# A change to a kernel

A Trainium2 kernel in raw Bass. Each change is traced through the code before it is run; then its result is given, and at the end why.

## The inputs

From the reference program:

~~~python
D_MODEL = 1024
BATCH = 1
SEQ = 512
DEPTH = 2
CTX_LEN = 256
GRID_W = 64
HEAD_DIM = 64
ROPE_BASE = 10000.0
EPS = 1e-6
NEG_INF = -1e30
GDN_HEADS = D_MODEL // 128
GDN_DIM = 64
GDN_CHUNK = 64
SHORT_CONV = 3
DIFF_HEADS = D_MODEL // 256
DIFF_DIM = 64
DIFF_VDIM = 2 * DIFF_DIM
Q_BLOCK = 128
SWA_HEADS = D_MODEL // 128
SWA_KV_HEADS = 2
SWA_GROUP = SWA_HEADS // SWA_KV_HEADS
SWA_WINDOW = 128
SWA_BLOCK = 128
HY_CH = D_MODEL // 2
HY_ORDER = 2
HY_BANDS = 16
HY_EMB = 1 + 2 * HY_BANDS
HY_HID = 64
HY_MIN_DECAY = math.log(1e-2) / 1.5
HY_MAX_DECAY = math.log(1e-2) / 0.3
D_FF = ((8 * D_MODEL // 3 + 127) // 128) * 128
FFN_CONV = 3
N_MOD = 6
AB_SPLITS = (3 * GDN_HEADS * GDN_DIM, GDN_HEADS * GDN_DIM, 2 * GDN_HEADS, 2 * GDN_HEADS,
             DIFF_HEADS * 2 * DIFF_DIM, DIFF_HEADS * 2 * DIFF_DIM, DIFF_HEADS * DIFF_VDIM)
AB_OUT = GDN_HEADS * GDN_DIM + DIFF_HEADS * DIFF_VDIM
CD_OUT = SWA_HEADS * HEAD_DIM + HY_CH
~~~

The reference program's inputs, by name, type and shape:

~~~text
x: float32 [1, 512, 1024]
c: float32 [1, 1024]
ctx: float32 [1, 256, 1024]
c_ctx: float32 [1024]
w_mod: float32 [2, 1024, 6144]
b_mod: float32 [2, 6144]
norm_g: float32 [2, 4, 1024]
ffn_w_up: float32 [2, 1024, 5632]
ffn_conv: float32 [2, 3, 5632]
ffn_w_down: float32 [2, 2816, 1024]
ab_w_in: float32 [1, 1024, 3616]
ab_w_out: float32 [1, 1024, 1024]
gdn_conv: float32 [1, 3, 1536]
gdn_a_log: float32 [1, 2, 8]
gdn_dt_bias: float32 [1, 2, 8]
gdn_norm_g: float32 [1, 64]
diff_lambda: float32 [1, 4, 64]
diff_norm_g: float32 [1, 128]
cd_w_in: float32 [1, 1024, 2304]
cd_w_out: float32 [1, 1024, 1024]
swa_sink: float32 [1, 8]
hy_conv: float32 [1, 3, 1536]
hy_w1: float32 [1, 33, 64]
hy_b1: float32 [1, 64]
hy_w2: float32 [1, 64, 64]
hy_b2: float32 [1, 64]
hy_w3: float32 [1, 64, 2048]
hy_freq: float32 [1, 2, 64]
hy_bias: float32 [1, 2, 512]
~~~

## The kernel

This version passes the check below. Parts that the changes do not touch are left out, as marked.

~~~python
import math
from contextlib import ExitStack
import numpy as np
import concourse.bass as bass
from concourse import mybir
F32 = mybir.dt.float32
ALU = mybir.AluOpType
ACT = mybir.ActivationFunctionType
AX = mybir.AxisListType
D = 1024
KT = D // 128
N_X, N_Z = 512, 256
N_ALL = N_X + N_Z
TX, TZ = N_X // 128, N_Z // 128
TT = TX + TZ
D_FF = 2816
FT = D_FF // 128
EPS = 1e-6
HEAD = 64
# ... lines 20 to 23 left out
CX, CZ = N_X // CHUNK, N_Z // CHUNK
# ... lines 25 to 64 left out
    both = lambda a: np.tile(a, (2, 1))
# ... lines 66 to 107 left out
        self.ps = ctx.enter_context(nc.psum_tensor("banks", [128, 8, 512], F32))
# ... lines 109 to 117 left out
        self.stat = self.room(256)
# ... lines 119 to 121 left out
        self.small = self.room(12 * 96 + 16)
# ... lines 123 to 166 left out
    def link(ins):
        count[0] += 1
        ins.then_inc(sem, 1)
        eng.wait_ge(sem, count[0])
# ... lines 171 to 179 left out
    def sem(name):
        c.spent.append(c.nc.alloc_semaphore(f"{name}_{n}"))
        return c.spent[-1]
# ... lines 183 to 185 left out
def load_inputs(c):
    nc, a = c.nc, c.a
    st, sem = stage(c)
# ... lines 189 to 198 left out
    with st, nc.Block() as block:
        table_in, rows_in, x_in, z_in = sem("table_in"), sem("rows_in"), sem("x_in"), sem("z_in")
        turned, columns = sem("turned"), sem("columns")
# ... lines 202 to 221 left out
        def _(pe):
            pe.wait_ge(table_in, 16)
            pe.wait_ge(rows_in, 16 * n_rows)
            for j, n in enumerate(sizes):
                last = nc.tensor.transpose(c.ps[:, j, 0:n], rows[0:n, j, :], c.tab["ident"][0:n, 0:n])
                last.then_inc(turned, 1)
        @block.vector
        def _(dve):
            for j, n in enumerate(sizes):
                dve.wait_ge(turned, j + 1)
# ... lines 232 to 249 left out
        self.mod, self.bias = c.arena[:, o:o + 1536], c.arena[:, o + 1536:o + 3072]
# ... lines 251 to 280 left out
    st, sem = stage(c)
# ... lines 282 to 305 left out
def spread_modulation(c, l):
    nc = c.nc
    st, sem = stage(c)
# ... lines 309 to 311 left out
    with st, nc.Block() as block:
        gate_rows, turned, columns = sem("gate_rows"), sem("turned"), sem("columns")
        gate, spread_dve, spread_act, act_chain = sem("gate"), sem("spread_dve"), sem("spread_act"), sem("act_chain")
        @block.tensor
        def _(pe):
# ... lines 317 to 323 left out
            last.then_inc(turned, 1)
# ... lines 325 to 338 left out
        def _(dve):
# ... lines 340 to 344 left out
            dve.wait_ge(turned, 1)
# ... lines 346 to 361 left out
        def _(act):
            link = chain(act, act_chain)
            if l == 0:
                for t in range(TT):
                    link(nc.scalar.activation(c.arena[:, 0:D], token_tile(c, t), ACT.Square,
                                              accum_out=norm_squares(c)[:, t:t + 1]))
            for n in range(4):
                w, r = n // 2, n % 2
                act.wait_ge(gate, n + 1)
                for g in range(2, 4):
                    nc.scalar.activation(c.gates[:, w, r, 256 * g:256 * g + 256],
                                         c.ps[:, 4 * (n % 2) + g, 0:256], ACT.Copy).then_inc(spread_act, 1)
# ... lines 374 to 377 left out
def norm_to_features(c, m, tiles):
    nc = c.nc
    st, sem = stage(c)
    y = c.arena[:, D:3 * D].rearrange("p (b d) -> p b d", b=2)
    rstd = c.stat[:, 0:TT]
    ht = ht_view(c)
    with st, nc.Block() as block:
        act_chain, stats, scaled = sem("act_chain"), sem("stats"), sem("scaled")
        turned, act_out, dve_out = sem("turned"), sem("act_out"), sem("dve_out")
        @block.scalar
        def _(act):
# ... lines 389 to 391 left out
            nc.scalar.activation(rstd[:, 0:n], rstd[:, 0:n], ACT.Exp, scale=-0.5).then_inc(stats, 1)
            for t in tiles:
                act.wait_ge(turned, 2 * t + 1)
                r = int(t >= TX)
                for k in range(4):
                    nc.scalar.activation(ht[:, k, t * 128:(t + 1) * 128], c.ps[:, (t % 4) * 2, k * 128:(k + 1) * 128],
                                         ACT.Identity, scale=c.coef[:, m, 0, r, k:k + 1],
                                         bias=c.coef[:, m, 1, r, k:k + 1]).then_inc(act_out, 1)
        @block.vector
        def _(dve):
            dve.wait_ge(stats, 1)
            for i in range(len(tiles) + 1):
                if i < len(tiles):
                    if i >= 2:
                        dve.wait_ge(turned, 2 * (i - 1))
                    nc.vector.tensor_scalar(y[:, i % 2, :], token_tile(c, tiles[i]), rstd[:, i:i + 1], None,
                                            ALU.mult).then_inc(scaled, 1)
                if i:
                    t = tiles[i - 1]
                    r = int(t >= TX)
                    dve.wait_ge(turned, 2 * i)
# ... lines 413 to 418 left out
        def _(pe):
            for t in tiles:
# ... lines 421 to 424 left out
                for k in range(KT):
                    last = nc.tensor.transpose(c.ps[:, (t % 4) * 2 + k // 4, (k % 4) * 128:(k % 4 + 1) * 128],
                                               y[:, t % 2, k * 128:(k + 1) * 128], c.tab["ident"])
                    if k % 4 == 3:
                        last.then_inc(turned, 1)
# ... lines 430 to 435 left out
        both = chunks(w)
# ... lines 437 to 456 left out
def project_features(c, name, n_tiles, dst, kind, z=N_Z, taps=None, cols=256, ahead=RING):
    nc = c.nc
    st, sem = stage(c)
# ... lines 460 to 467 left out
    with st, nc.Block() as block:
        product, drained, done, last_out = sem("product"), sem("drained"), sem("done"), sem("last_out")
        rotated, dve_chain = sem("rotated"), sem("dve_chain")
# ... lines 471 to 501 left out
        def _(act):
# ... lines 503 to 505 left out
            for n in range(n_tiles):
                act.wait_ge(product, n + 1)
                px, pz = c.ps[:, 2 * (n % slots), :], c.ps[:, 2 * (n % slots) + 1, 0:z]
                if kind == "rope":
                    if n >= 2:
                        act.wait_ge(done, n - 1)
                    nc.scalar.activation(raw[:, n % 2, :], px, ACT.Copy).then_inc(drained, 1)
                elif conv:
                    nc.scalar.activation(dst[:, n, 0:N_X], px, ACT.Identity, scale=taps(1, n)).then_inc(drained, 1)
                else:
                    nc.scalar.activation(dst[:, n, 0:N_X], px, ACT.Silu if kind == "silu" else ACT.Copy)\
                        .then_inc(drained, 1)
                if z:
                    if conv:
                        nc.scalar.activation(dst[:, n, N_X:N_X + z], pz, ACT.Identity,
                                             scale=taps(1, n)).then_inc(drained, 1)
                    else:
                        nc.scalar.activation(dst[:, n, N_X:N_X + z], pz, ACT.Silu if kind == "silu" else ACT.Copy)\
# ... lines 524 to 529 left out
        def _(dve):
            link = chain(dve, dve_chain)
            for n in range(n_tiles):
# ... lines 533 to 539 left out
                elif conv:
# ... lines 541 to 543 left out
def convolve(c, link, y, px, pz, z, tap):
    v = c.nc.vector
    parts = [(y[:, 0:N_X], px, N_X)] + ([(y[:, N_X:N_X + z], pz, z)] if z else [])
    for out, src, n in parts:
        step = v.scalar_tensor_tensor(out[:, 1:n], src[:, 0:n - 1], tap(0), out[:, 1:n], ALU.mult, ALU.add)
        if n == parts[-1][2]:
            link(step)
    for out, src, n in parts:
        step = v.scalar_tensor_tensor(out[:, 0:n - 1], src[:, 1:n], tap(2), out[:, 0:n - 1], ALU.mult, ALU.add)
    return step
def project_tokens(c, name, src, k_tiles, loads_per, cols, tiles, dst, mod_layer=None, squares=False):
    nc = c.nc
    st, sem = stage(c)
# ... lines 557 to 561 left out
    units = [(j, t) for j in range(n_chunks) for t in tiles]
    m = Modulation(c, mod_layer)
    assert not side or m.LOADS == len(units) // 2
    with st, nc.Block() as block:
        product, act_out, dve_out = sem("product"), sem("act_out"), sem("dve_out")
        mod_in, mod_used, mod_drained, rows_in = sem("mod_in"), sem("mod_used"), sem("mod_drained"), sem("rows_in")
        act_chain = sem("act_chain")
# ... lines 569 to 600 left out
        def _(act):
            link = chain(act, act_chain)
            junk = c.small[:, 512:512 + cols]
            if side:
                m.load_rows(act, rows_in)
            def square(n):
                j, t = units[n]
                act.wait_ge(dve_out if n % 2 else act_out, n // 2 + 1)
                link(nc.scalar.activation(junk, dst(t, j), ACT.Square,
                                          accum_out=branch_squares(c, n_chunks)[:, t, j:j + 1]))
            for n, (j, t) in enumerate(units):
                if n % 2 == 0:
                    act.wait_ge(product, n + 1)
                    nc.scalar.activation(dst(t, j), c.ps[:, n % n_banks, 0:cols], ACT.Copy).then_inc(act_out, 1)
# ... lines 615 to 628 left out
                    dve.wait_ge(mod_used, 4 * (part + 1))
                    m.drain(part, 6 + part % 2).then_inc(mod_drained, 1)
def outc(c):
    return c.arena[:, 0:KT * N_ALL].rearrange("p (k t) -> p k t", k=KT)
def diff_buffers(c):
    o = KT * N_ALL
    qk = c.arena[:, o:o + 8 * N_ALL].rearrange("p (k t) -> p k t", k=8)
    v = c.arena[:, o + 8 * N_ALL:o + 8 * N_ALL + TT * 512].rearrange("p (t e) -> p t e", t=TT)
    return qk, v, o + 8 * N_ALL + TT * 512
def lambda_value(c):
    nc, a = c.nc, c.a
    st, sem = stage(c)
    lam = c.small[:, 0:256].rearrange("p (u d) -> p u d", u=4)
    prod = c.small[:, 256:384].rearrange("p (u d) -> p u d", u=2)
    dots = c.stat[:, 200:202]
    with st, nc.Block() as block:
        rows_in, multiplied, summed, exps, link_sem = (sem(n) for n in ("rows_in", "multiplied", "summed", "exps", "link"))
        @block.sync
        def _(sp):
            sp.dma_start(lam, a["diff_lambda"][0].partition_broadcast(128)).then_inc(rows_in, 16)
            sp.dma_start(c.stat[:, 204:205], a["diff_norm_g"][0].unsqueeze(1)).then_inc(rows_in, 16)
        @block.vector
        def _(dve):
            link = chain(dve, link_sem)
            dve.wait_ge(rows_in, 32)
            link(nc.vector.tensor_tensor(prod, lam[:, 0:4:2, :], lam[:, 1:4:2, :], ALU.mult))
            nc.vector.tensor_reduce(dots, prod, AX.X, ALU.add).then_inc(summed, 1)
            dve.wait_ge(exps, 1)
            link(nc.vector.tensor_tensor(c.stat[:, 203:204], dots[:, 1:2], dots[:, 0:1], ALU.subtract))
            link(nc.vector.tensor_scalar(c.stat[:, 203:204], c.stat[:, 203:204], -LAM_INIT, None, ALU.add))
            link(nc.vector.tensor_scalar(c.stat[:, 204:205], c.stat[:, 204:205], 1.0 - LAM_INIT, None, ALU.mult))
        @block.scalar
        def _(act):
            act.wait_ge(summed, 1)
            nc.scalar.activation(dots, dots, ACT.Exp).then_inc(exps, 1)
def diff_attention(c):
    nc = c.nc
    st, sem = stage(c)
    qk, v, o = diff_buffers(c)
    out = outc(c)
    prob = c.arena[:, o:o + 6 * N_ALL].rearrange("p (b s m) -> p b s m", b=3, s=2)
    o += 6 * N_ALL
# ... lines 671 to 705 stand in the diff
                    pe.wait_ge(turned_sb, u)
                for m in keys(u):
                    last = nc.tensor.transpose(turn[:, m * 128:(m + 1) * 128],
                                               prob[:, u % 3, 0, m * 128:(m + 1) * 128], c.tab["ident"])
                last.then_inc(turned_ps, 1)
            def values(u):
                pe.wait_ge(turned_sb, u + 1)
                if u >= 2:
# ... lines 714 to 729 stand in the diff
                pe.wait_ge(normed, h + 1)
                if h >= 2:
                    pe.wait_ge(written, h - 1)
                for t in range(TT):
                    last = nc.tensor.transpose(flat[:, (h % 2) * 1024 + t * 128:(h % 2) * 1024 + (t + 1) * 128],
                                               by_unit[:, h * TT + t, :], c.tab["ident"])
                last.then_inc(back, 1)
        @block.scalar
        def _(act):
            link = chain(act, act_chain)
            def exps(u, s):
                first = units[u][2]
# ... lines 742 to 753 stand in the diff
                    if u >= 2:
                        act.wait_ge(valued, u - 1)
# ... lines 756 to 772 stand in the diff
                                     scale=c.stat[:, 204:205]).then_inc(written, 1)
        @block.vector
        def _(dve):
# ... lines 776 to 805 stand in the diff
                                        .to_broadcast([128, TT, 128]), ALU.mult).then_inc(normed, 1)
def gdn_buffers(c):
    o = KT * N_ALL
    qkv = c.arena[:, o:o + 12 * N_ALL].rearrange("p (k t) -> p k t", k=12)
    gate = c.arena[:, o + 12 * N_ALL:o + 16 * N_ALL].rearrange("p (k t) -> p k t", k=4)
    return qkv, gate, o + 16 * N_ALL
SMALL = ("g", "beta", "gc", "exp_gc", "exp_tail", "exp_last", "beta_exp_gc", "work")
def small(c, name):
    i = SMALL.index(name)
    return c.small[:, 96 * i:96 * i + 96]
def chunk_of(step, direction):
    if step < CZ:
        return N_X + CHUNK * (step if direction == 0 else CZ - 1 - step)
    return CHUNK * (step - CZ if direction == 0 else CX - 1 - (step - CZ))
def gdn_gates(c):
    nc, a = c.nc, c.a
    st, sem = stage(c)
    lo, _ = c.range_of["gdn_gates"]
    ht = ht_view(c)
    ba = gdn_buffers(c)[1][0:32, 0, :]
    raw = c.arena[:, c.arena_size - 192:].rearrange("p (s v) -> p s v", v=8)
    va = c.arena[:, c.arena_size - 400:c.arena_size - 384]
    rates = va[:, 0:16].rearrange("p (v s) -> p v s", v=2)
    by_head = c.arena[:, c.arena_size - 384:c.arena_size - 352].rearrange("p (i s) -> p i s", i=2)
    s24 = lambda n: small(c, n).rearrange("p (s v) -> p s v", v=4)
    by_dir = lambda ap, d: ap.rearrange("p (s u v) -> p s u v", u=2, v=4)[:, :, d, :]
    with st, nc.Block() as block:
        consts_in, product, drained, picked, summed = (sem(n) for n in ("consts_in", "product", "drained", "picked", "summed"))
        act_step, dve_step, rates_in = sem("act_step"), sem("dve_step"), sem("rates_in")
        @block.sync
        def _(sp):
            for i, name in enumerate(("gdn_a_log", "gdn_dt_bias")):
                sp.dma_start(by_head[:, i, :], a[name][0].rearrange("u h -> (u h)").partition_broadcast(128))\
                    .then_inc(consts_in, 16)
            c.issue(sp, "gdn_gates", lambda j: (product, 1))
        @block.tensor
        def _(pe):
            c.arrived(pe, lo)
            w = c.slot(lo, KT, 32)
            for x, n, bank in ((0, N_X, 0), (N_X, N_Z, 1)):
                for k in range(KT):
# ... lines 847 to 859 left out
            for r in range(2):
                nc.tensor.matmul(c.ps[:, 3 + r, 0:48], c.tab["tri2"][:, r * 128:(r + 1) * 128], by_dir(small(c, "g"), r),
                                 start=True, stop=True)
            nc.tensor.matmul(c.ps[:, 5, 0:96], c.tab["heads"], small(c, "g"), start=True, stop=True).then_inc(summed, 1)
        @block.vector
        def _(dve):
# ... lines 866 to 873 left out
            for hh in range(2):
                half = slice(64 * hh, 64 * hh + 64)
# ... lines 876 to 886 left out
            link(v.reciprocal(s24("beta"), s24("beta")))
# ... lines 888 to 890 left out
            g4 = small(c, "g").rearrange("p (s u v) -> p s u v", u=2, v=4)
# ... lines 892 to 894 left out
            for r in range(2):
                link(v.tensor_copy(by_dir(small(c, "gc"), r), c.ps[:, 3 + r, 0:48].rearrange("p (s v) -> p s v", v=4)))
            link(v.tensor_copy(small(c, "exp_last"), c.ps[:, 5, 0:96]))
            link(v.tensor_tensor(small(c, "exp_tail"), small(c, "exp_last"), small(c, "gc"), ALU.subtract))
            dve.wait_ge(act_step, 7)
            link(v.tensor_tensor(small(c, "beta_exp_gc"), small(c, "beta"), small(c, "exp_gc"), ALU.mult))
        @block.scalar
        def _(act):
            link = chain(act, act_step)
            act.wait_ge(dve_step, 1)
            link(nc.scalar.activation(s24("beta"), raw[:, :, 0:4], ACT.Exp, scale=-1.0))
            act.wait_ge(dve_step, 4)
            link(nc.scalar.activation(s24("work"), s24("work"), ACT.Exp))
            link(nc.scalar.activation(rates[:, 0, :], rates[:, 0, :], ACT.Exp))
            link(nc.scalar.activation(s24("work"), s24("work"), ACT.Ln, bias=1.0))
            act.wait_ge(dve_step, 14)
            nc.scalar.activation(small(c, "exp_gc"), small(c, "gc"), ACT.Exp).then_inc(act_step, 1)
            nc.scalar.activation(small(c, "exp_last"), small(c, "exp_last"), ACT.Exp).then_inc(act_step, 1)
            nc.scalar.activation(small(c, "exp_tail"), small(c, "exp_tail"), ACT.Exp).then_inc(act_step, 1)
def head_norm(c, buf, tiles, n_sum, extra, finish, sq, root):
    nc = c.nc
    st, sem = stage(c)
    sq, root = (ap.rearrange("p (b t) -> p b t", t=N_ALL) for ap in (sq, root))
    flat = c.ps.rearrange("p b n -> p (b n)")
    with st, nc.Block() as block:
        squared, summed, logged, rooted, dve_chain = \
            (sem(n) for n in ("squared", "summed", "logged", "rooted", "dve_chain"))
# ... lines 922 to 932 left out
        def _(act):
            def square(n):
                if n < len(tiles):
                    if n >= 2:
                        act.wait_ge(summed, n - 1)
                    nc.scalar.activation(sq[:, n % 2, :], buf[:, tiles[n], :], ACT.Square).then_inc(squared, 1)
            square(0)
            for n in range(len(tiles)):
                square(n + 1)
                act.wait_ge(summed, n + 1)
                nc.scalar.activation(root[:, n, :], flat[:, (n % 4) * 1024:(n % 4) * 1024 + N_ALL],
                                     ACT.Ln, bias=EPS, scale=1.0 / n_sum).then_inc(logged, 1)
            for n in range(len(tiles)):
                act.wait_ge(logged, n + 1)
                nc.scalar.activation(root[:, n, :], root[:, n, :], ACT.Exp, bias=extra(n),
                                     scale=-0.5).then_inc(rooted, 1)
        @block.vector
        def _(dve):
            link = chain(dve, dve_chain)
            for n in range(len(tiles)):
                dve.wait_ge(rooted, n + 1)
# ... lines 954 to 965 left out
def chunk_products(c):
    nc = c.nc
    st, sem = stage(c)
# ... lines 969 to 971 left out
    bank = lambda g, what: c.ps[:, 4 * (g % 2) + what, :]
    groups = N_ALL // 128
    q_and_k = qkv.rearrange("p (u k) t -> p k u t", u=3)[:, :, 0:2]
    def place(copy, g, what, cross):
        for chunk in range(2):
            hh = 1 - chunk if cross else chunk
            t = slice(128 * g + 64 * chunk, 128 * g + 64 * chunk + 64)
            src = bank(g, what)[64 * chunk:64 * chunk + 64, :].rearrange("p (v h e) -> p v h e", v=4, h=2)[:, :, hh]
            last = copy((k_rows, v)[what][64 * hh:64 * hh + 64, :, t], src)
        return last
    with st, nc.Block() as block:
        turned, multiplied, dve_drained, act_drained = (sem(n) for n in ("turned", "multiplied", "dve_drained", "act_drained"))
        @block.tensor
        def _(pe):
            for g in range(groups):
# ... lines 987 to 992 left out
                last.then_inc(turned, 1)
                for half in range(2):
                    t = slice(128 * g + 64 * half, 128 * g + 64 * half + 64)
                    for p in range(4):
                        for hh in range(2):
                            pa = slice(64 * hh, 64 * hh + 64)
# ... lines 999 to 1003 left out
        def _(act):
            for g in range(groups):
                act.wait_ge(turned, g + 1)
                copy = lambda dst, src: nc.scalar.activation(dst, src, ACT.Copy)
                place(copy, g, 0, False)
                place(copy, g, 1, False).then_inc(act_drained, 1)
        @block.vector
        def _(dve):
            for g in range(groups):
                dve.wait_ge(act_drained, g + 1)
                place(nc.vector.tensor_copy, g, 0, True)
                place(nc.vector.tensor_copy, g, 1, True)
                dve.wait_ge(multiplied, g + 1)
                for half in range(2):
                    t = slice(128 * g + 64 * half, 128 * g + 64 * half + 64)
# ... lines 1019 to 1024 left out
class DeltaBuffers:
    def __init__(self, c):
        qkv, _, o = gdn_buffers(c)
        x, z = (ap.rearrange("p t d -> p (t d)") for ap in (c.x, c.z))
        cut = lambda ap, at: [ap[:, i:i + 512] for i in range(at, ap.shape[1] - 511, 512)]
        pool = cut(c.arena, o + 4 * N_ALL) + cut(c.ring, 4 * N_ALL) + [c.tab["cos"], c.tab["sin"]] + idle_tables(c)
        pool += cut(x, 0) + cut(z, 0)
        take = lambda n: [pool.pop() for _ in range(n)]
        self.q, self.k, self.v = (qkv[:, 4 * i:4 * i + 4, :] for i in range(3))
        self.kd, self.Y, self.S, self.T, self.X, self.D = (take(2) for _ in range(6))
        self.A, self.E, self.qd = (take(4) for _ in range(3))
        self.g_tri, self.kept, self.r, self.k_tail = take(4)
        self.v_new = self.r
def delta_rule(c):
    nc = c.nc
    st, sem = stage(c)
# ... lines 1041 to 1047 left out
    rows = lambda name, s: small(c, name)[:, 8 * s:8 * s + 8].unsqueeze(2).to_broadcast([128, 8, 64])
    rows_r = lambda name, s, r: small(c, name)[:, 8 * s + 4 * r:8 * s + 4 * r + 4].unsqueeze(2).to_broadcast([128, 4, 64])
# ... lines 1050 to 1054 left out
    halves = (slice(0, 64), slice(64, 128))
    NL = len(LEVELS)
    PE_STEPS, DVE_STEPS = 2 + 2 * NL, 2 + 3 * NL
    first = lambda s: s < CZ // 2 or CZ <= s < CZ + CX // 2
    GR, LEVEL, REC, OUT = 0, (1, 2), (3, 4), 5
    blocks = [(p, pa, slice(64 * p, 64 * p + 64)) for p in range(4) for pa in halves]
    both = [(pa, slice(64 * n, 64 * n + 64)) for n in range(8) for pa in halves]
    pair = lambda b: (2 * b, 2 * b + 1) if 0 <= b < STEPS // 2 else None
    with st, nc.Block() as block:
# ... lines 1064 to 1067 left out
        qk_ready, inverse, out_ps, out_added = (sem(n) for n in ("qk_ready", "inverse", "out_ps", "out_added"))
        level_ps, level_sb, less_eye, of_four = ([sem(f"{n}{i}") for i in range(2)]
                                                 for n in ("level_ps", "level_sb", "less_eye", "of_four"))
        state, v_ready, kept = (sem(n) for n in ("state", "v_ready", "kept"))
# ... lines 1072 to 1074 left out
        def _(pe):
# ... lines 1076 to 1107 left out
            def new_values(s):
                pe.wait_ge(inverse, s + 1)
# ... lines 1110 to 1187 left out
        def _(act):
            f = nc.scalar.activation
            def row_decay(s):
# ... lines 1191 to 1193 left out
                f(m.qd[s % 4], c.ps[:, GR, :], ACT.Exp).then_inc(decays_q, 1)
            def decay(s):
                f(m.E[s % 4], m.E[s % 4], ACT.Abs).then_inc(abs_done, 1)
                act.wait_ge(abs_done, s + 1)
                f(m.E[s % 4], m.E[s % 4], ACT.Exp, scale=-1.0).then_inc(decays, 1)
            def inverse_of_four(s):
                act.wait_ge(level_ps[s % 2], PE_STEPS * (s // 2) + 2)
                f(m.D[s % 2], c.ps[:, LEVEL[s % 2], :], ACT.Copy).then_inc(of_four[s % 2], 1)
            def values(s):
                for r in range(2):
                    act.wait_ge(v_ps[r], s + 1)
                f(m.v_new.rearrange("p (u n) -> p u n", u=2), c.ps[:, REC[0]:REC[1] + 1, 0:256], ACT.Copy).then_inc(v_ready, 1)
# ... lines 1206 to 1230 left out
        def _(pool):
# ... lines 1232 to 1242 left out
            def below_four(s):
# ... lines 1244 to 1246 left out
                tt(four(m.X[s % 2]), four(m.A[s % 4]), mask(0), ALU.mult).then_inc(n_ready, 1)
            def from_eye(s):
                pool.wait_ge(n_ready, s + 1)
                if s >= 2:
                    pool.wait_ge(inverse, s - 1)
                tt(eight(m.D[s % 2]), eye, eight(m.X[s % 2]), ALU.subtract).then_inc(less_eye[s % 2], 1)
# ... lines 1253 to 1269 left out
            def scale_inverse(s):
# ... lines 1271 to 1274 left out
                tt(eight(m.Y[s % 2]), eight(m.D[s % 2]), rows("beta", s), ALU.mult).then_inc(inverse, 1)
# ... lines 1276 to 1280 left out
            def keep_state(s):
                pool.wait_ge(state, s + 1)
                tt(eight(m.kept), eight(m.S[s % 2]), rows("exp_last", s), ALU.mult).then_inc(kept, 1)
# ... lines 1284 to 1316 left out
        def _(dve):
# ... lines 1318 to 1327 left out
            def turn_four(s):
                dve.wait_ge(n_ready, s + 1)
                v.transpose(m.T[s % 2], m.X[s % 2]).then_inc(level_sb[s % 2], 1)
# ... lines 1331 to 1333 left out
            def turn_inverse_of_four(s):
                dve.wait_ge(of_four[s % 2], s // 2 + 1)
                v.transpose(m.X[s % 2], m.D[s % 2]).then_inc(level_sb[s % 2], 1)
# ... lines 1337 to 1343 left out
            def turn(s, n):
                dve.wait_ge(level_sb[s % 2], DVE_STEPS * (s // 2) + 5 + 3 * n)
                v.transpose(m.X[s % 2], m.D[s % 2]).then_inc(level_sb[s % 2], 1)
# ... lines 1347 to 1351 left out
            def states(s):
                for r in range(2):
                    dve.wait_ge(state_ps[r], s + 1)
                dve.wait_ge(kept, s + 1)
# ... lines 1356 to 1431 left out
    st, sem = stage(c)
# ... lines 1433 to 1454 left out
def mix_and_up(c, l, z, name, src):
    nc, a = c.nc, c.a
    st, sem = stage(c)
    tiles = list(range(TT if z else TX))
    last_pair = len(tiles) - 2
    units = [(j, t) for p in tiles[::2] for j in range(4) for t in (p, p + 1)]
# ... lines 1461 to 1469 left out
    junk, wide_junk = c.arena[:, o + 4 * D:o + 4 * D + 256], c.small[:, 0:D]
    rstd, norm_rstd = c.stat[:, 0:TT], c.stat[:, 16:16 + TT]
    squares = branch_squares(c, 4)
    early, late = ((0, N_X), (N_X, N_ALL)) if z else ((0, 256), (256, N_X))
    with st, nc.Block() as block:
        product, act_out, dve_out, squared = (sem(n) for n in ("product", "act_out", "dve_out", "squared"))
        summed, rooted, scaled_branch, added = (sem(n) for n in ("summed", "rooted", "scaled_branch", "added"))
        norm_rooted, scaled, turned, act_norm, dve_norm = (sem(n) for n in ("norm_rooted", "scaled", "turned",
                                                                          "act_norm", "dve_norm"))
        act_chain, up_product, drained, convolved, gated, done, dve_chain = \
            (sem(n) for n in ("act_chain", "up_product", "drained", "convolved", "gated", "done", "dve_chain"))
# ... lines 1481 to 1485 left out
        def _(pe):
# ... lines 1487 to 1496 left out
            def turn(i):
# ... lines 1498 to 1504 left out
                last.then_inc(turned, 1)
# ... lines 1506 to 1553 left out
        def _(act):
            f = nc.scalar.activation
            square_link, link = chain(act, squared), chain(act, act_chain)
            def keep(n):
                j, t = units[n]
                act.wait_ge(product, n + 1)
                if t >= 4:
                    act.wait_ge(turned, t - 3)
                f(y[:, t % 4, 256 * j:256 * j + 256], c.ps[:, unit_banks[n % 4], 0:256], ACT.Copy).then_inc(act_out, 1)
# ... lines 1563 to 1566 left out
            def branch_root(i):
                act.wait_ge(summed, i + 1)
                f(rstd[:, i:i + 1], rstd[:, i:i + 1], ACT.Sqrt, bias=EPS, scale=1.0 / D).then_inc(rooted, 1)
            def norm_root(i):
                act.wait_ge(added, i + 1)
                link(f(wide_junk, token_tile(c, i), ACT.Square, accum_out=norm_squares(c)[:, i:i + 1]))
                f(norm_rstd[:, i:i + 1], norm_squares(c)[:, i:i + 1], ACT.Sqrt, bias=EPS, scale=1.0 / D).then_inc(norm_rooted, 1)
            def modulate(i):
                act.wait_ge(turned, i + 1)
# ... lines 1576 to 1596 left out
            for n in range(FT):
                for half in range(2):
# ... lines 1599 to 1603 left out
                    f(dst[:, 0:N_X], c.ps[:, bank, :], ACT.Identity, scale=middle_tap(n, half)).then_inc(drained, 1)
                    if z:
                        f(dst[:, N_X:n_all], c.ps[:, bank + 1, 0:z], ACT.Identity,
                          scale=middle_tap(n, half)).then_inc(drained, 1)
# ... lines 1608 to 1611 left out
        def _(dve):
# ... lines 1613 to 1615 left out
            def keep(n):
                j, t = units[n]
                dve.wait_ge(product, n + 1)
                if t >= 4:
                    dve.wait_ge(turned, t - 3)
                v.tensor_copy(y[:, t % 4, 256 * j:256 * j + 256], c.ps[:, unit_banks[n % 4], 0:256]).then_inc(dve_out, 1)
            def sum_squares(i):
                dve.wait_ge(squared, per_pair * (i // 2) + 7 + i % 2)
                v.reduce_sum(rstd[:, i:i + 1], squares[:, i, :], AX.X).then_inc(summed, 1)
            def add(i):
                dve.wait_ge(rooted, i + 1)
# ... lines 1627 to 1631 left out
            def scale(i):
# ... lines 1633 to 1635 left out
            def modulate(i):
                dve.wait_ge(turned, i + 1)
# ... lines 1638 to 1674 left out
class Spread:
    def __init__(self, c, l, sem):
        self.c, self.l, self.m = c, l, Modulation(c, l)
        self.turned, self.columns, self.gate_rows, self.gate, self.gates_dve, self.gates_act = (
            sem(n) for n in ("columns_turned", "columns", "gate_rows", "gate", "gates_dve", "gates_act"))
    def turn_columns(self, half, banks):
# ... lines 1681 to 1688 left out
        last.then_inc(self.turned, 1)
    def keep_columns(self, dve, half, banks):
        c = self.c
        v = c.nc.vector
        dve.wait_ge(self.turned, half + 1)
# ... lines 1694 to 1734 left out
class RowChain:
    def __init__(self, c, sem, n_chunks, ht=None):
# ... lines 1737 to 1739 left out
        self.rstd, self.norm_rstd = c.stat[:, 0:TT], c.stat[:, 16:16 + TT]
        self.junk = c.small[:, 512:512 + 128]
        names = ("squared", "summed", "rooted", "inverted", "gated", "added", "norm_squared", "norm_rooted", "norm_inverted",
                 "scaled", "turned", "act_norm", "dve_norm")
        (self.squared, self.summed, self.rooted, self.inverted, self.gated, self.added, self.norm_squared, self.norm_rooted,
         self.norm_inverted, self.scaled, self.turned, self.act_norm, self.dve_norm) = (sem(n) for n in names)
    def sum_squares(self, dve, i, squared):
        dve.wait_ge(self.squared, squared)
        self.c.nc.vector.reduce_sum(self.rstd[:, i:i + 1], self.squares[:, i, :], AX.X).then_inc(self.summed, 1)
    def branch_root(self, act, i):
        act.wait_ge(self.summed, i + 1)
        self.c.nc.scalar.activation(self.rstd[:, i:i + 1], self.rstd[:, i:i + 1], ACT.Sqrt, bias=EPS,
                                    scale=1.0 / D).then_inc(self.rooted, 1)
    def add(self, dve, i):
        c, y = self.c, self.y
        v = c.nc.vector
        dve.wait_ge(self.rooted, i + 1)
        v.reciprocal(self.rstd[:, i:i + 1], self.rstd[:, i:i + 1]).then_inc(self.inverted, 1)
# ... lines 1758 to 1762 left out
    def norm_root(self, act, i):
        c = self.c
        act.wait_ge(self.added, i + 1)
        c.nc.scalar.activation(self.y[:, i, :], token_tile(c, i), ACT.Square,
                               accum_out=norm_squares(c)[:, i:i + 1]).then_inc(self.norm_squared, 1)
        act.wait_ge(self.norm_squared, i + 1)
        c.nc.scalar.activation(self.norm_rstd[:, i:i + 1], norm_squares(c)[:, i:i + 1], ACT.Sqrt, bias=EPS,
                               scale=1.0 / D).then_inc(self.norm_rooted, 1)
    def scale(self, dve, i):
        v = self.c.nc.vector
        dve.wait_ge(self.norm_rooted, i + 1)
        v.reciprocal(self.norm_rstd[:, i:i + 1], self.norm_rstd[:, i:i + 1]).then_inc(self.norm_inverted, 1)
# ... lines 1775 to 1777 left out
    def turn(self, pe, i, banks):
# ... lines 1779 to 1786 left out
        last.then_inc(self.turned, 1)
    def modulate_act(self, act, i, banks):
        c = self.c
        act.wait_ge(self.turned, i + 1)
# ... lines 1791 to 1795 left out
    def modulate_dve(self, dve, i, banks):
        c = self.c
        dve.wait_ge(self.turned, i + 1)
# ... lines 1799 to 1804 left out
class Down:
    CHUNKS, BANKS = 8, 4
    def __init__(self, c, l, groups, sem, rows, side=None):
        self.c, self.rows, self.side = c, rows, side
        self.lo = c.range_of[f"down{l}"][0]
        self.units = [(u, j, t) for u, group in enumerate(groups) for j in range(self.CHUNKS) for t in group]
# ... lines 1811 to 1844 left out
    def keep_act(self, act, n):
        _, j, t = self.units[n]
        act.wait_ge(self.product, n + 1)
        self.c.nc.scalar.activation(self.rows.y[:, t, 128 * j:128 * j + 128], self.c.ps[:, n % self.n_banks, 0:128],
                                    ACT.Copy).then_inc(self.act_out, 1)
# ... lines 1850 to 1860 left out
    def square(self, act, n):
# ... lines 1862 to 1865 left out
        self.c.nc.scalar.activation(self.rows.junk, self.rows.y[:, t, 128 * j:128 * j + 128], ACT.Square,
                                    accum_out=self.rows.squares[:, t, j:j + 1]).then_inc(self.rows.squared, 1)
class Features:
    def __init__(self, c, name, n_tiles, dst, kind, sem, banks, z=0, taps=None, cols=256, work=None):
        self.c, self.name, self.n_tiles, self.dst, self.kind, self.z, self.taps = c, name, n_tiles, dst, kind, z, taps
        self.lo, self.per, self.banks, self.cols = c.range_of[name][0], cols // 128, banks, cols
        self.per_tile = 2 if z else 1
        names = ("product", "drained", "done", "rotated", "chain")
        self.product, self.drained, self.done, self.rotated, self.dve_chain = (sem(f"{name}_{n}") for n in names)
# ... lines 1875 to 1930 left out
        link = chain(dve, self.dve_chain)
# ... lines 1932 to 1946 left out
    st, sem = stage(c)
# ... lines 1948 to 2104 left out
def down_and_store(c):
    nc = c.nc
    st, sem = stage(c)
    rows = RowChain(c, sem, Down.CHUNKS)
    down = Down(c, 1, [(0, 1), (2, 3)], sem, rows)
    n_units, half = len(down.units), len(down.units) // 2
# ... lines 2111 to 2168 left out
def cd_buffers(c):
# ... lines 2170 to 2180 left out
    prob = take(3 * 640).rearrange("p (b m) -> p b m", b=3)
    turned = take(2 * 640).rearrange("p (b m) -> p b m", b=2)
    return out, q, k, k2, v, prob, turned, u, work
def window_attention(c):
    nc, a = c.nc, c.a
    st, sem = stage(c)
    out, q_, k_, k2, v_, prob, turned, _, _ = cd_buffers(c)
    top, neg, total, sink_exp = (c.stat[:, 2 * i:2 * i + 2] for i in range(4))
    sink, neg_sink = c.stat[:, 16:24], c.stat[:, 24:32]
    units = [(q, h) for q in range(TX) for h in range(8)]
    n_units = len(units)
    scale = HEAD ** -0.5
    flat = c.ps.rearrange("p b n -> p (b n)")
    score = lambda u: flat[:, (u % 2) * 1024:(u % 2) * 1024 + 640]
    turn = flat[:, 2048:2048 + 640]
    window = lambda q: range(max(0, q - 1), min(TX, q + 2))
    tiles = lambda q: [TX, TX + 1] + list(window(q))
    with st, nc.Block() as block:
        names = ("sink_in", "ready", "scored", "maxed", "exped", "sink_exped", "weighed", "turned_ps", "turned_sb",
                 "valued", "written", "dve_chain")
        sink_in, ready, scored, maxed, exped, sink_exped, weighed, turned_ps, turned_sb, valued, written, dve_chain = \
# ... lines 2202 to 2206 left out
        def _(pe):
            pe.wait_ge(ready, 1)
            for i in range(n_units + 3):
                if i < n_units:
# ... lines 2211 to 2214 left out
                    lhs, keys, s = q_[pa, h // 2, q * 128:(q + 1) * 128], k2[pa, h // 4, :], score(i)
                    w = window(q)
                    first = w[0] * 128
# ... lines 2218 to 2246 left out
        def _(act):
            for i in range(n_units + 2):
# ... lines 2249 to 2255 left out
                if i < n_units:
# ... lines 2257 to 2261 left out
                    nc.scalar.activation(prob[:, i % 3, 0:n], score(i)[:, 0:n], ACT.Exp, bias=neg[:, i % 2:i % 2 + 1],
                                         scale=scale, accum_out=total[:, i % 2:i % 2 + 1]).then_inc(exped, 1)
                    nc.scalar.activation(sink_exp[:, i % 2:i % 2 + 1], sink[:, h:h + 1], ACT.Exp,
                                         bias=neg[:, i % 2:i % 2 + 1]).then_inc(sink_exped, 1)
# ... lines 2266 to 2326 left out
        self.small = c.small[:, 0:256]
def turn_tiles(c, jobs, copies=()):
    nc = c.nc
    st, sem = stage(c)
    with st, nc.Block() as block:
        turned, act_out, dve_out, copied = sem("turned"), sem("act_out"), sem("dve_out"), sem("copied")
# ... lines 2333 to 2358 left out
    st, sem = stage(c)
# ... lines 2360 to 2403 left out
def filter_lags(c, hy, order):
    nc = c.nc
    st, sem = stage(c)
    sq = hy.tmp
    with st, nc.Block() as block:
        product, decayed, squared, used, summed, act_chain, combined = \
# ... lines 2410 to 2459 left out
def transform(c, src, hy, values, finish, finish_pool=None, join=None):
    nc = c.nc
    st, sem = stage(c)
    with st, nc.Block() as block:
# ... lines 2464 to 2476 left out
        def _(dve):
            link = chain(dve, chained)
            for f in range(2):
                for s in range(2):
                    dve.wait_ge(product, 2 * f + s + 1)
                    dve.wait_ge(even_out, 2 * f + s + 1)
                    total, mirrored, odd = values(s, 0, f), values(s, 1, f), c.ps[:, 4 * f + 2 * s + 1, :]
# ... lines 2484 to 2510 left out
    st, sem = stage(c)
# ... lines 2512 to 2541 left out
        first = 256 * (t % 2) + t // 2
# ... lines 2543 to 2557 left out
        for mirror, total in enumerate((one, other)):
# ... lines 2559 to 2624 left out
~~~

## The check

Each version is built for the chip and then run in the instruction-level simulator with its race detector on. The run must end, and the outputs must be finite and agree with the reference within bounds. A version can fail by a data race, a semaphore race, a deadlock, NaN or inf, wrong values, a read of memory that it has not written, or a refusal by the build. The simulator fills memory that was never written with NaN and refuses most reads of bytes that still belong to an earlier tile. The race detector takes semaphore waits and drains, with what follows from them, as order. Queue order serves between TensorE's matmuls and transposes, except in the row-tile case below; on another engine it does not order a compute instruction's write after an earlier compute instruction's read, whatever the distance. It also counts as data races, when nothing orders them, two engines on one PSUM bank and 32-partition quadrant, reads included; two matmuls from different row tiles of one tiling mode into one bank and quadrant; and two Pool instructions in which different Q7 cores both read or both write the same 16 partitions, the cores being counted from each operand's start partition. A wait on an engine's compute instruction covers its earlier compute instructions. Most reads of SBUF or PSUM bytes last written under another tensor's name are refused, padding included.

## Change 1, to the kernel above

~~~diff
--- before.py
+++ after.py
@@ -671,35 +671,48 @@
     turned = c.arena[:, o:o + 2 * N_ALL].rearrange("p (b m) -> p b m", b=2)
     raw = out[:, 0:4, :]
     by_unit = raw.rearrange("p k t -> p (k t)").rearrange("p (n e) -> p n e", e=128)
-    top, neg, total, lam = (c.stat[:, i * 4:i * 4 + 4].rearrange("p (b s) -> p b s", b=2) for i in range(4))
+    top, neg = (c.stat[:, i * 4:i * 4 + 4].rearrange("p (b s) -> p b s", b=2) for i in range(2))
+    total = c.stat[:, 64:72].rearrange("p (b s) -> p b s", s=2)
+    inverse = c.stat[:, 72:80].rearrange("p (b s) -> p b s", s=2)
+    ratio = c.stat[:, 80:84]
     rstd = c.stat[:, 16:16 + 4 * TT]
-    junk = c.small[:, 0:128]
+    junk = c.small[:, 768:896]
     units = [(q, h, 0) for h in range(4) for q in range(TX)] + [(q, h, N_X) for h in range(4) for q in (TX, TX + 1)]
     n_units = len(units)
     place = lambda u: units[u][1] * TT + units[u][0]
     scale = HEAD ** -0.5
     flat = c.ps.rearrange("p b n -> p (b n)")
-    score = lambda s: flat[:, s * 1024:s * 1024 + N_ALL]
-    turn = flat[:, 2048:2048 + N_ALL]
+    def score(u, s):
+        o = 1536 * (u % 2) + N_ALL * s
+        return flat[:, o:o + N_ALL]
+    turn = flat[:, 3072:3072 + N_ALL]
+    valued_at = lambda u: flat[:, 3840 + 128 * (u % 2):3968 + 128 * (u % 2)]
     with st, nc.Block() as block:
-        scored, maxed, exped, weighed = sem("scored"), sem("maxed"), sem("exped"), sem("weighed")
+        scored, maxed, exped, weighed = [sem("scored_0"), sem("scored_1")], sem("maxed"), sem("exped"), sem("weighed")
         turned_ps, turned_sb, valued, kept = sem("turned_ps"), sem("turned_sb"), sem("valued"), sem("kept")
         rooted, normed, back, written = sem("rooted"), sem("normed"), sem("back"), sem("written")
-        dve_chain, act_chain = sem("dve_chain"), sem("act_chain")
+        dve_chain, act_chain, bank_shared = sem("dve_chain"), sem("act_chain"), sem("bank_shared")
         def keys(u):
             return range(units[u][2] // 128, TT)
         @block.tensor
         def _(pe):
-            def scores(u, s):
+            def scores(u):
                 q, h, first = units[u]
-                if u:
-                    pe.wait_ge(exped, 2 * (u - 1) + s + 1)
-                r = slice(64 * s, 64 * s + 64)
-                lhs = qk[r, h, q * 128:(q + 1) * 128]
-                if not first:
-                    nc.tensor.matmul(score(s)[:, 0:N_X], lhs, qk[r, 4 + h, 0:N_X], start=True, stop=True)
-                nc.tensor.matmul(score(s)[:, N_X:N_ALL], lhs, qk[r, 4 + h, N_X:N_ALL],
-                                 start=True, stop=True).then_inc(scored, 1)
+                if u >= 2:
+                    pe.wait_ge(exped, 2 * (u - 2) + 2)
+                cut = 1024 - N_ALL
+                parts = [(1, N_X, N_ALL), (0, N_X, N_ALL)] if first else \
+                    [(0, 0, N_X), (1, 0, cut), (1, cut, N_ALL), (0, N_X, N_ALL)]
+                for s, a, b in parts:
+                    r = slice(64 * s, 64 * s + 64)
+                    if (s, a, first) == (0, N_X, 0):
+                        pe.wait_ge(bank_shared, u + 1)
+                    last = nc.tensor.matmul(score(u, s)[:, a:b], qk[r, h, q * 128:(q + 1) * 128], qk[r, 4 + h, a:b],
+                                            start=True, stop=True)
+                    if b == N_ALL:
+                        last.then_inc(scored[s], 1)
+                    elif s:
+                        last.then_inc(bank_shared, 1)
             def turn_unit(u):
                 pe.wait_ge(weighed, u + 1)
                 if u:
@@ -714,16 +727,14 @@
                     pe.wait_ge(kept, u - 1)
                 h = units[u][1]
                 for m in keys(u):
-                    last = nc.tensor.matmul(c.ps[:, 6 + u % 2, 0:128], turned[:, u % 2, m * 128:(m + 1) * 128],
+                    last = nc.tensor.matmul(valued_at(u), turned[:, u % 2, m * 128:(m + 1) * 128],
                                             v[:, m, h * 128:(h + 1) * 128], start=m == keys(u)[0], stop=m == TT - 1)
                 last.then_inc(valued, 1)
             for i in range(n_units + 3):
                 if i < n_units:
-                    scores(i, 0)
+                    scores(i)
                 if 0 <= i - 2 < n_units:
                     turn_unit(i - 2)
-                if i < n_units:
-                    scores(i, 1)
                 if 0 <= i - 3 < n_units:
                     values(i - 3)
             for h in range(4):
@@ -742,12 +753,13 @@
                 act.wait_ge(maxed, 2 * u + s + 1)
                 if u >= 3:
                     act.wait_ge(turned_ps, u - 2)
-                nc.scalar.activation(prob[:, u % 3, s, first:N_ALL], score(s)[:, first:N_ALL], ACT.Exp,
+                nc.scalar.activation(prob[:, u % 3, s, first:N_ALL], score(u, s)[:, first:N_ALL], ACT.Exp,
                                      bias=neg[:, u % 2, s:s + 1], scale=scale,
-                                     accum_out=total[:, u % 2, s:s + 1]).then_inc(exped, 1)
+                                     accum_out=total[:, u % 4, s:s + 1]).then_inc(exped, 1)
             for i in range(n_units + 4):
                 if i < n_units:
                     exps(i, 0)
+                    exps(i, 1)
                 if 0 <= i - 2 < n_units:
                     u = i - 2
                     act.wait_ge(turned_ps, u + 1)
@@ -756,17 +768,15 @@
                     first = units[u][2]
                     nc.scalar.activation(turned[:, u % 2, first:N_ALL], turn[:, first:N_ALL],
                                          ACT.Copy).then_inc(turned_sb, 1)
-                if i < n_units:
-                    exps(i, 1)
                 if 0 <= i - 4 < n_units:
                     u = i - 4
                     act.wait_ge(valued, u + 1)
-                    nc.scalar.activation(by_unit[:, place(u), :], c.ps[:, 6 + u % 2, 0:128], ACT.Copy).then_inc(kept, 1)
+                    nc.scalar.activation(by_unit[:, place(u), :], valued_at(u), ACT.Copy,
+                                         scale=inverse[:, u % 4, 0:1]).then_inc(kept, 1)
                     act.wait_ge(kept, u + 1)
                     link(nc.scalar.activation(junk, by_unit[:, place(u), :], ACT.Square,
                                               accum_out=rstd[:, place(u):place(u) + 1]))
-            link(nc.scalar.activation(rstd, rstd, ACT.Ln, bias=EPS, scale=1.0 / 128))
-            nc.scalar.activation(rstd, rstd, ACT.Exp, scale=-0.5).then_inc(rooted, 1)
+            nc.scalar.activation(rstd, rstd, ACT.Sqrt, bias=EPS, scale=1.0 / 128).then_inc(rooted, 1)
             for h in range(4):
                 act.wait_ge(back, h + 1)
                 nc.scalar.activation(out[:, 4 + h, :], flat[:, (h % 2) * 1024:(h % 2) * 1024 + N_ALL], ACT.Copy,
@@ -776,30 +786,31 @@
             link = chain(dve, dve_chain)
             def maxima(u, s):
                 first = units[u][2]
-                dve.wait_ge(scored, 2 * u + s + 1)
-                link(nc.vector.reduce_max(top[:, u % 2, s:s + 1], score(s)[:, first:N_ALL], AX.X))
+                dve.wait_ge(scored[s], u + 1)
+                link(nc.vector.reduce_max(top[:, u % 2, s:s + 1], score(u, s)[:, first:N_ALL], AX.X))
                 if u >= 2:
                     dve.wait_ge(exped, 2 * u - 2)
                 nc.vector.tensor_scalar(neg[:, u % 2, s:s + 1], top[:, u % 2, s:s + 1], -scale, None,
                                         ALU.mult).then_inc(maxed, 1)
             for i in range(n_units + 1):
                 if i < n_units:
-                    maxima(i, 0)
+                    for s in range(2):
+                        maxima(i, s)
                 if i:
                     u = i - 1
                     first = units[u][2]
-                    b = u % 2
+                    b = u % 4
                     dve.wait_ge(exped, 2 * u + 2)
-                    link(nc.vector.reciprocal(total[:, b, :], total[:, b, :]))
-                    link(nc.vector.tensor_tensor(lam[:, b, 1:2], total[:, b, 1:2], c.stat[:, 203:204], ALU.mult))
-                    link(nc.vector.tensor_scalar(prob[:, u % 3, 1, first:N_ALL], prob[:, u % 3, 1, first:N_ALL],
-                                                 lam[:, b, 1:2], None, ALU.mult))
-                    nc.vector.scalar_tensor_tensor(prob[:, u % 3, 0, first:N_ALL], prob[:, u % 3, 0, first:N_ALL],
-                                                   total[:, b, 0:1], prob[:, u % 3, 1, first:N_ALL],
+                    if u >= 4:
+                        dve.wait_ge(kept, u - 3)
+                    link(nc.vector.reciprocal(inverse[:, b, :], total[:, b, :]))
+                    link(nc.vector.scalar_tensor_tensor(ratio[:, b:b + 1], inverse[:, b, 1:2], c.stat[:, 203:204],
+                                                        total[:, b, 0:1], ALU.mult, ALU.mult))
+                    nc.vector.scalar_tensor_tensor(prob[:, u % 3, 0, first:N_ALL], prob[:, u % 3, 1, first:N_ALL],
+                                                   ratio[:, b:b + 1], prob[:, u % 3, 0, first:N_ALL],
                                                    ALU.mult, ALU.add).then_inc(weighed, 1)
-                if i < n_units:
-                    maxima(i, 1)
             dve.wait_ge(rooted, 1)
+            link(nc.vector.reciprocal(rstd, rstd))
             for h in range(4):
                 units_of = by_unit[:, h * TT:(h + 1) * TT, :]
                 nc.vector.tensor_tensor(units_of, units_of, rstd[:, h * TT:(h + 1) * TT].unsqueeze(2)
~~~

### Trace

1. The diff, hunk by hunk.
   - Buffers: `total` and `inverse` become four-deep in `c.stat[:, 64:80]`, `ratio` is `c.stat[:, 80:84]`, and `junk` moves to `c.small[:, 768:896]`.
   - PSUM map: `score(u, s)` starts at `1536 * (u % 2) + 768 * s`, `turn` covers 3072:3840, and `valued_at(u)` lies in 3840:4096.
   - Semaphores: `scored` splits into two and `bank_shared` is new.
   - PE: `scores(u)` issues both score sets, in `parts` order, and `values` writes `valued_at(u)`.
   - ACT: both `exps` run together. The kept copy scales by `inverse`. `Ln`/`Exp` becomes `Sqrt`.
   - DVE: both `maxima` run together. The weighing uses `ratio`, and a reciprocal of `rstd` is added.

2. Sizes and new addresses. A bank holds 512 fp32.
   - Even u: `score(u, 0)` is 0:768, which is bank 0 and columns 0:256 of bank 1. `score(u, 1)` is 768:1536, which is columns 256:512 of bank 1 and all of bank 2.
   - Odd u: the same shape in banks 3, 4 and 5, with bank 4 shared.
   - `turn` is bank 6 and columns 0:256 of bank 7. `valued_at` is columns 256:512 of bank 7.
   - `c.small` has 12*96+16 = 1168 columns, so 768:896 fits. `c.stat` has 256 columns. The new 64:84 is clear of `rstd` at 16:40 and of 203 and 204.

3. Does any matmul cross a bank, or do two row tiles collide? With u = 0, first = 0 and cut = 256, the parts are:
   - (0,0,512) → 0:512, bank 0.
   - (1,0,256) → 768:1024, bank 1.
   - (1,256,768) → 1024:1536, bank 2.
   - (0,512,768) → 512:768, bank 1.

   Each stays inside one bank. The two writers of bank 1 use rows 64:128 and rows 0:64, which are different row tiles. Between them stands `pe.wait_ge(bank_shared, u + 1)`. The increment comes from (1,0,256), where `b` is not `N_ALL` and `s` is 1. One increment per unit over units 0 to 15 makes u+1 the right count. Units 16 to 23 have first = 512 and write 1280:1536 (bank 2) and 512:768 (bank 1) for even u, so no bank is shared. This pair closes.

4. Reuse of a score set at u+2. `pe.wait_ge(exped, 2 * (u - 2) + 2)` needs both exps of unit u-2. Those waited on `maxed`, which followed the maxima reads. At u = 2 the wait is for 2, so both readers of banks 0 to 2 are finished. At u = 23 it is for 44, the exps of units 0 to 21. Closed.

5. Can DVE and ACT read the shared score bank together?
   - For u = 0, DVE runs `maxima(0, 0)`, whose `neg` write increments `maxed` to 1. DVE then goes straight to `maxima(0, 1)`, whose `reduce_max` reads 768:1536, columns 256:512 of bank 1 included.
   - DVE's only wait before that read is `dve.wait_ge(scored[s], u + 1)`, apart from the link of its own previous reduction.
   - ACT's `exps(0, 0)` waits `act.wait_ge(maxed, 2 * u + s + 1)`, that is 1. It then reads `score(0, 0)[:, 0:768]`, columns 0:256 of bank 1 included.
   - Nothing makes that ACT read wait for `maxima(0, 1)`, whose signal is `maxed` = 2. Nothing makes `maxima(0, 1)` wait for `exped`: the `exped` wait stands under `if u >= 2`, after the reduction, and there names older units.

   Both reads cover 128 partitions, so all quadrants of bank 1 are touched by two engines with no order. The Trainium skill's PSUM page says ScalarE and VectorE reading one bank × quadrant collide even at disjoint columns, and the check counts reads. This is a data race in the first unit, repeated through u = 15 on bank 1 or 4. In units 16 to 23 the two reads fall in different banks. Before the change the sets began at 0 and 1024, so they shared no bank.

6. Is bank 7 safe between `values` and the `turn` copy? On PE, `turn_unit(1)` in iteration 3 increments `turned_ps` to 2. `values(0)` then waits `turned_sb` ≥ 1 and writes 3840:3968 in bank 7. ACT's copy of unit 1 waits `turned_ps` ≥ 2 and reads `turn[:, 0:768]`, bank 7 included; its `valued` wait starts at u = 2 and asks only for u-1. So the copy of unit u is unordered with `values(u - 1)`: a second bank conflict, PE write against ACT read.

   The other direction is open too. `turn_unit(u)` waits for `turned_sb` u, and the kept read of unit u-3 follows that copy on ACT. At u = 3 it waits for `turned_sb` 3, while `kept` of unit 0 comes after that copy. No PE wait covers that read of bank 7.

7. Do the `values` groups lose their accumulation bits to a transpose in bank 7? On PE, `turn_unit(i - 2)` is fully issued before `values(i - 3)`, and all matmuls of one group stand together. The group's `start=True` clears the bank, but no other group is open then. Data already in `turn` is kept, since only bits are cleared. Closed.

8. Is the arithmetic the same? `c.stat[:, 203:204]` holds exp(dot1) − exp(dot0) − LAM_INIT, the negative lambda. `ratio` is inverse1 × (−lambda) × total0, and prob0 + ratio × prob1 is later scaled by inverse0 in the kept copy. That equals prob0/total0 − lambda × prob1/total1. `Sqrt` followed by the DVE reciprocal equals the former `Ln`/`Exp(-0.5)`. Values agree.

9. Hazards on the small columns.
   - `inverse[:, u % 4]` is rewritten after `dve.wait_ge(kept, u - 3)`, which covers the copy of unit u-4.
   - `total` is rewritten by `exps(u)` after `turned_ps` ≥ u-2, which follows `weighed` of unit u-3 and hence the older reads.
   - `ratio` is read after a `link`, and the copy's `inverse` read follows `valued`, hence `weighed`.
   - The `Sqrt` over `rstd` follows the last linked `Square`, and its `rooted` gates the DVE reciprocal, itself linked before use.

   All closed.

10. Deadlock? DVE weighing of u needs `kept` of unit u-4, which needs `values(u - 4)` in PE iteration u-1. That iteration asks at most for weighing of u-3, done in an earlier DVE trip. `scores(u + 1)` needs only the exps of u-1. The loop advances, and no cycle appears.

11. Weighing. Arithmetic, slot reuse, row-tile order and progress hold. Two bank sharings do not. The first met is DVE `maxima(0, 1)` against ACT `exps(0, 0)` on bank 1, unordered on every schedule. The bank 7 pairs come later and are of the same kind. The forecast is a data race by PSUM bank conflict.

Verdict before the run: it fails with a data race (chance of passing: 3 in 100).

### Result

The version failed with a data race.

~~~text
PsumBankConflict: PSUM bank conflict (core 0): Activation READ(banks) and the earlier DVE READ(banks) both use PSUM bank 1, partitions 0-31, and nothing orders them: the earlier instruction is DVE instruction #124 and engine Activation is only synchronized with DVE instructions through #123.
Prior Instruction I-2016 : DVE TensorReduce wait:S[scored_1_8]>=1 out=[dt.float32@mem_set+10482:[[53200, 128], [1, 1]]] in=[dt.float32@banks_set+768:[[4096, 128], [1, 768]]] op=AluOpType.max axis=AxisListType.X  update:S[dve_chain_8]++1
Current Instruction I-1673 : ACT Activation wait:S[maxed_8]>=1 out=[dt.float32@mem_set+45697:[[53200, 128], [1, 768]], dt.float32@mem_set+10545:[[53200, 128], [1, 1]]] in=[dt.float32@banks_set:[[4096, 128], [1, 768]], dt.float32@mem_set+10485:[[53200, 128], [1, 1]], 0.125, 0] func=ActivationFunctionType.Exp  update:S[exped_8]++1
~~~

## Trying a fix

Step 5 found this: DVE #124, `maxima(0, 1)`, reads bank 1 from 768; ACT's `exps(0, 0)` reads 0:768 at `maxed` 1, covering DVE through #123. `exps` must await both maxima. Step 6's bank 7 pairs need `values` after the next turn copy and the previous kept copy.

~~~diff
--- before.py
+++ after.py
@@ -723,7 +723,7 @@
                 last.then_inc(turned_ps, 1)
             def values(u):
-                pe.wait_ge(turned_sb, u + 1)
-                if u >= 2:
-                    pe.wait_ge(kept, u - 1)
+                pe.wait_ge(turned_sb, min(u + 2, n_units))
+                if u:
+                    pe.wait_ge(kept, u)
                 h = units[u][1]
                 for m in keys(u):
@@ -751,5 +751,5 @@
             def exps(u, s):
                 first = units[u][2]
-                act.wait_ge(maxed, 2 * u + s + 1)
+                act.wait_ge(maxed, 2 * u + 2)
                 if u >= 3:
                     act.wait_ge(turned_ps, u - 2)
~~~

Both maxima now precede either exp. On bank 7 the order becomes `turn_unit(u + 1)`, its copy, kept copy u-1, `values(u)`, `turn_unit(u + 2)`. The kept copy of u-1 needs only `values(u - 1)`, and the turn copy of u+1 follows a transpose already issued, so no cycle appears. `min` caps the last count at 24. The remaining risk is an unprinted user of `c.stat[:, 64:84]` or a value fault hidden so far. Chance of passing: 88 in 100.

The patched version passed the check.

The run confirms that the patched version passes; it was not run on a chip. It does not prove the `values` hunk alone. The patch cures the fault but gives up the overlap of `exps(u, 0)` with `maxima(u, 1)`, needlessly in units 16 to 23. A wait for `exped` ≥ 2u+1 before the reduction of `maxima(u, 1)` would order the reported pair too, but it gives up the same overlap, and it was not run. "needs only `values(u - 1)`" is false: that copy also stands behind `exps(u + 3)` on ACT.

## Why change 1 failed

The deciding rule is the check's: two engines on one PSUM bank and quadrant need an order, reads included. The Trainium skill's PSUM page supports it for the chip: overlapping ScalarE and VectorE reads there raise `PSUM_COLLISION`, and colliding reads mostly return wrong data. A chip would be harmed when the reads overlap. Before the change the sets shared no bank, so a wait per set was enough.

The trace in hindsight. Step 5 decided it and names the reported pair, bank and waits.

Step 6 is false in "No PE wait covers that read of bank 7". `values(2)` has `pe.wait_ge(kept, u - 1)`, which asks for `kept` ≥ 1 and covers unit 0. It comes after the transposes of `turn_unit(3)`, so that conflict still stands.

Step 6 also missed a third bank 7 pair: `values(u)` waits only for `kept` of u-2 and can meet the kept read of u-1.

Step 10 is too narrow in "needs only the exps of u-1": `scores(u + 1)` also stands behind `turn_unit(u - 2)` and `values(u - 3)` on PE. Its conclusion, that no cycle appears, holds.

The failing run stopped earlier, so no message shows the bank 7 pairs; they rest on the code. The patched version orders all three: `values(u)` waits for `turned_sb` of the next unit and `kept` of the previous one, and `turn_unit(u + 2)` follows it on PE.

To carry over. When a change packs two PSUM tiles so that they share a bank and quadrant, recheck the order of every two accesses there from different engines, writes and reads alike, reads against reads included. A wait for one's own columns may no longer suffice.
